# A change to a kernel

A Trainium2 kernel in raw Bass. Each change is traced through the code before it is run; then its result is given, and at the end why.

## The inputs

From the reference program:

~~~python
D_MODEL = 2048
BATCH = 1
SEQ = 512
DEPTH = 1
CHUNK = 64
Q_BLOCK = 128
N_HEADS = 16
Q_LORA = 512
KV_LORA = 512
QK_NOPE = 128
QK_ROPE = 64
V_HEAD = 128
MLA_WIDTH = N_HEADS * V_HEAD
ROPE_THETA = 10000.0
LRU_WIDTH = D_MODEL
LRU_BLOCKS = 16
LRU_BLOCK_DIM = LRU_WIDTH // LRU_BLOCKS
CONV_K = 4
LRU_C = 8.0
PLE_DIM = 256
EPS = 1e-6
IN_SIZES = (Q_LORA, KV_LORA, QK_ROPE, MLA_WIDTH, LRU_WIDTH, LRU_WIDTH, D_MODEL, D_MODEL)
IN_TOTAL = sum(IN_SIZES)
IN_SPLITS = tuple(int(s) for s in np.cumsum(IN_SIZES)[:-1])
kernel_name = "hybrid_mla_rglru_gated_merge"
_drawn_inputs = setup_inputs
def setup_inputs(seed: int = 0) -> dict:
    key = jax.random.key(seed)
    ks = jax.random.split(key, 32)
    f32 = jnp.float32
    def nrm(k, shape, fan_in):
        return jax.random.normal(k, shape, f32) * (fan_in ** -0.5)
    def gain(k, shape):
        return 1.0 + 0.02 * jax.random.normal(k, shape, f32)
    x = jax.random.normal(ks[0], (BATCH, SEQ, D_MODEL), f32)
    p = jax.random.normal(ks[1], (DEPTH, BATCH, SEQ, PLE_DIM), f32)
    offset = jax.random.randint(ks[2], (BATCH, 1), 0, 4096, dtype=jnp.int32)
    positions = offset + jnp.arange(SEQ, dtype=jnp.int32)[None, :]
    u = jax.random.uniform(ks[3], (DEPTH, LRU_WIDTH), f32, 0.9, 0.999)
    a0 = u ** (1.0 / LRU_C)
    lru_lambda = jnp.log(a0) - jnp.log1p(-a0)
    return {
        "x": x,
        "p": p,
        "positions": positions,
        "attn_norm": gain(ks[4], (DEPTH, D_MODEL)),
        "w_in": nrm(ks[5], (DEPTH, D_MODEL, IN_TOTAL), D_MODEL),
        "q_a_norm": gain(ks[6], (DEPTH, Q_LORA)),
        "w_q_b": nrm(ks[7], (DEPTH, Q_LORA, N_HEADS * (QK_NOPE + QK_ROPE)), Q_LORA),
        "kv_a_norm": gain(ks[8], (DEPTH, KV_LORA)),
        "w_kv_b": nrm(ks[9], (DEPTH, KV_LORA, N_HEADS * (QK_NOPE + V_HEAD)), KV_LORA),
        "conv_w": nrm(ks[10], (DEPTH, CONV_K, LRU_WIDTH), CONV_K),
        "conv_b": 0.01 * jax.random.normal(ks[11], (DEPTH, LRU_WIDTH), f32),
        "w_rg": nrm(ks[12], (DEPTH, LRU_BLOCKS, LRU_BLOCK_DIM, LRU_BLOCK_DIM), LRU_BLOCK_DIM),
        "b_rg": 0.01 * jax.random.normal(ks[13], (DEPTH, LRU_WIDTH), f32),
        "w_ig": nrm(ks[14], (DEPTH, LRU_BLOCKS, LRU_BLOCK_DIM, LRU_BLOCK_DIM), LRU_BLOCK_DIM),
        "b_ig": 0.01 * jax.random.normal(ks[15], (DEPTH, LRU_WIDTH), f32),
        "lru_lambda": lru_lambda,
        "w_o_mla": nrm(ks[16], (DEPTH, MLA_WIDTH, D_MODEL), MLA_WIDTH),
        "w_o_lru": nrm(ks[17], (DEPTH, LRU_WIDTH, D_MODEL), LRU_WIDTH),
        "w_out": nrm(ks[18], (DEPTH, D_MODEL, D_MODEL), D_MODEL),
        "ple_norm": gain(ks[19], (DEPTH, D_MODEL)),
        "w_ple_gate": nrm(ks[20], (DEPTH, D_MODEL, D_MODEL), D_MODEL),
        "w_ple": nrm(ks[21], (DEPTH, PLE_DIM, D_MODEL), PLE_DIM),
        "final_norm": gain(ks[22], (D_MODEL,)),
    }
def setup_inputs(seed=0):
    import zlib
    import numpy as np
    out = dict(_drawn_inputs(seed))
    spreads = {}
    factors = {'attn_norm': 8.0,
     'q_a_norm': 8.0,
     'kv_a_norm': 8.0,
     'conv_b': 15.438,
     'b_rg': 64.0,
     'b_ig': 64.0,
     'ple_norm': 64.0,
     'final_norm': 7.988,
     'p': 3.193,
     'w_ple_gate': 4.781,
     'w_ple': 3.193}
    for name, (base, spread) in spreads.items():
        noise = np.random.default_rng([zlib.crc32(name.encode()), seed]).standard_normal(out[name].shape)
        drawn = base * np.exp(spread * noise) if base else spread * noise
        out[name] = __import__('jax').numpy.asarray(drawn.astype(out[name].dtype))
    for name, factor in factors.items():
        out[name] = (out[name] * factor).astype(out[name].dtype)
    return out
~~~

## The kernel

This version passes the check below. Parts that the changes do not touch are left out, as marked.

~~~python
from contextlib import ExitStack
import numpy as np
import concourse.bass as bass
from concourse import mybir
F32 = mybir.dt.float32
F32R = mybir.dt.float32r
I32 = mybir.dt.int32
ALU = mybir.AluOpType
ACT = mybir.ActivationFunctionType
AX_X = mybir.AxisListType.X
P = 128
EPS = 1e-6
LRU_C = 8.0
CHUNK = 64
QK_NOPE = 128
QK_ROPE = 64
V_HEAD = 128
ROPE_THETA = 10000.0
NEG = -2.0 ** 100
class Chain:
# ... lines 21 to 23 left out
    def __call__(self, ins, wait=True):
        ins.then_inc(self.sem, 1)
# ... lines 26 to 34 left out
def trunk_layer(nc, x, p, positions, vectors, conv_w, w_in, w_q_b, w_kv_b, w_rg, w_ig, w_o_mla, w_o_lru,
                w_out, w_ple_gate, w_ple, final_norm, rope_const, out):
    S, D = x.shape
# ... lines 38 to 41 left out
    KD = D // P
    KL = LORA // P
    KP = PLE // P
    W = 512
    NG = D // W
    RING = 4
    RAWC = 4
    SCALE = 1.0 / float(np.sqrt(QK_NOPE + QK_ROPE))
# ... lines 50 to 56 left out
    C_M = C_PLE + NG * KP
    C_LRU = C_M + 2 * KD
    C_M2 = C_LRU + 2 * KD
    C_LAT = C_M2 + 3 * KD
    C_U = (C_LRU, C_LRU + KD, C_M2 + KD, C_M2 + 2 * KD)
    C_M3 = C_LAT + 2 * KD
    C_QR = (C_M3 + 2 * RAWC, C_M3 + 4 * RAWC)
    C_ATT = C_M3 + KD + 2 * KL
    C_Y = C_ATT + NG * 3 * KL
    C_O = C_Y + 2 * NG * KD
    C_E = C_O + NG * KD
    C_END = C_E + NG * KD
# ... lines 69 to 80 left out
    H = S // 2
    LAG = 4
    V_ATTN, V_PLE, V_CB, V_BRG, V_BIG, V_LAM = (KD * n for n in range(6))
# ... lines 84 to 88 left out
    sig_scr = nc.dram_tensor("sig_scr", [2 * NG, P, 4, S], F32).ap()
    gate_scr = nc.dram_tensor("gate_scr", [2 * NG, P, 4, S], F32).ap()
    lru_scr = nc.dram_tensor("lru_scr", [NG, P, 4, S], F32).ap()
    o_scr = nc.dram_tensor("o_scr", [NG, P, 4, S], F32).ap()
    with ExitStack() as ctx:
        def sb(name, shape, dt=F32):
            return ctx.enter_context(nc.sbuf_tensor(name, shape, dt))
        def sem(name):
            return ctx.enter_context(nc.semaphore(name))
        def lay(*tensors):
            with ExitStack() as place:
                return [place.enter_context(nc.sbuf_tensor(n, s, d)) for n, s, d in tensors]
        sb("line_pad", [P, 96])
# ... lines 102 to 104 left out
            cut2 = place.enter_context(nc.sbuf_tensor("cut2", [P, 2, 7, 2, P], F32R))
        raw = sb("raw", [P, 2, RAWC, W])
        whi = sb("whi", [P, RING, W], F32R)
        wlo = sb("wlo", [P, RING, W], F32R)
# ... lines 109 to 116 stand in the diff
        spt = sb("spt", [P, 4, KD])
        ropec = sb("ropec", [P, 3])
        ssq = sb("ssq", [P, 3, TT * NG])
        nrm = sb("nrm", [P, 3, 4, TT])
        snb = sb("snb", [P, 2, TT])
        srs = sb("srs", [P, 2, TT])
        sri = sb("sri", [P, 2, TT])
        power = sb("power", [P, 1])
        sb("small_pad", [P, 112])
        R1, R2 = 2 * KD * S, 2 * KD * S
        hhi, hlo, xraw, sqj, praw, vrow, pthi, ptlo = lay(
            ("hhi", [P, KD, S], F32R), ("hlo", [P, KD, S], F32R),
            ("xraw", [P, TT, D], F32), ("sqj", [P, TT, D], F32),
            ("praw", [P, TT, PLE], F32), ("vrow", [P, 2, P], F32),
            ("pthi", [P, KP, S], F32R), ("ptlo", [P, KP, S], F32R))
        _, shi, slo, cut0, cut1, tw0, _ = lay(
            ("seven_r1", [P, R1], F32),
# ... lines 134 to 136 left out
        _, swhole, _ = lay(("seven_r12", [P, R1 + R2], F32), ("swhole", [P, 4, KD // 2, H], F32), ("whole_pad", [P, 8], F32))
        _, gg, mult, xc, xchi, xclo, rr, ii, _, graw, gwhi, gwlo = lay(
            ("lru_r1", [P, R1], F32), ("gg", [P, 4, S], F32),
            ("mult", [P, 4, S], F32), ("xc", [P, 4, S], F32), ("xchi", [P, 4, S], F32R),
            ("xclo", [P, 4, S], F32R), ("rr", [P, 4, S], F32), ("ii", [P, 4, S], F32),
            ("lru_pad", [P, R2 - 28 * S], F32),
            ("graw", [P, KD, 2 * P], F32), ("gwhi", [P, 4, 2 * P], F32R), ("gwlo", [P, 4, 2 * P], F32R))
        _, _, _, _, asq = lay(
            ("sq_r1", [P, R1], F32), ("sq_gg", [P, 4, S], F32), ("sq_mult", [P, 4, S], F32),
            ("sq_xc", [P, 4, S], F32), ("asq", [P, 4, S], F32))
        (_, qlhi, qllo, kvhi, kvlo, cosT, sinT, latq, latkv, tsw, krz, tmp, krw, krw2, posi, _, krhi, krlo0, krlo1) = lay(
            ("lat_r1", [P, R1], F32),
            ("qlhi", [P, KL, S], F32R), ("qllo", [P, KL, S], F32R),
            ("kvhi", [P, KL, S], F32R), ("kvlo", [P, KL, S], F32R),
            ("cosT", [P, S], F32), ("sinT", [P, S], F32),
            ("latq", [P, KL, S], F32), ("latkv", [P, KL, S], F32), ("tsw", [P, S], F32), ("krz", [P, S], F32),
            ("tmp", [P, 5, S], F32),
            ("krw", [P, KD, QK_ROPE], F32), ("krw2", [P, KD, 2 * QK_ROPE], F32R),
            ("posi", [P, S], I32), ("lat_pad", [P, 6 * S], F32),
            ("krhi", [P, S], F32R), ("krlo0", [P, S], F32R), ("krlo1", [P, S], F32R))
        krlo = (krlo0, krlo1)
        (qnhi, qnlo, knhi, knlo, vhi, vlo, prob, pjhi, pjlo, _, _, qrf, qr) = lay(
            ("qnhi", [P, 4, S], F32R), ("qnlo", [P, 4, S], F32R),
            ("knhi", [P, 4, S], F32R), ("knlo", [P, 4, S], F32R),
            ("vhi", [P, TT, W], F32R), ("vlo", [P, TT, W], F32R),
# ... lines 162 to 167 stand in the diff
        x1, x1hi, mhi, mlo, x1lo = lay(
            ("x1", [P, TT, D], F32), ("x1hi", [P, KD, S], F32R),
            ("mhi", [P, KD, S], F32R), ("mlo", [P, KD, S], F32R), ("x1lo", [P, KD, S], F32R))
        _, plep, gfin = lay(("ple_r1", [P, R1], F32), ("plep", [P, NG, TT, W], F32), ("gfin", [P, D], F32))
        ps = ctx.enter_context(nc.psum_tensor("ps", [P, 8, 512], F32))
# ... lines 173 to 180 left out
        (hi_ready, lo_ready, chunk_used, dve_step, act_step, consts_ready, p_landed, vec_landed, turned,
         pt_hi, pt_lo, vec_ready, stage_stored, sumsq_ready, root_asked, root_ready, xs_ready, h_hi,
         h_lo, sp_exp_asked, sp_exp_ready, sp_ready, gsig_ready, graw_landed, gw_hi, gw_lo, gates_done, xc_ready,
         xc_hi, xc_lo, ri_ready, decay_ready, var_ready, mult_ready, lgate_landed, lru_ready, tanh_ready, exp_ready) = map(sem, (
            "hi_ready lo_ready chunk_used dve_step act_step consts_ready p_landed vec_landed turned "
            "pt_hi pt_lo vec_ready stage_stored sumsq_ready root_asked root_ready xs_ready h_hi "
# ... lines 187 to 193 stand in the diff
         rstd1_ready, egate_ready, x2_ready, l_landed, rotated, out_stored, rope_raw,
# ... lines 195 to 201 stand in the diff
            "rstd1_ready egate_ready x2_ready l_landed rotated out_stored rope_raw "
            "lat_raw lat_square halves_swapped kr_summed last_done square_ready rstd2_ready").split())
        block = ctx.enter_context(nc.Block())
        X_SET = (0, 1, 0, 1)
# ... lines 206 to 223 left out
        TURN = {0: (0, 0, 0), 1: (1, 0, 4 * P), 3: (1, 3 * P, 7 * P), 2: (2, 0, 8 * P)}
        TURN_BANKS = ((0, 0, 4 * P), (1, 4 * P, 4 * P), (2, 8 * P, 2 * P))
        qr_heads = qr[:].rearrange("q (u e) n -> q u e n", e=2)
        def head_rows(e):
            return slice(e * QK_ROPE, (e + 1) * QK_ROPE)
# ... lines 229 to 235 left out
        def _(sp):
            sp.dma_start(praw[:], p.rearrange("(t q) n -> q t n", q=P)).then_inc(p_landed, 16)
            def slot_free(r, i=0, stride=0):
                if r >= 2:
                    sp.wait_ge(lo_ready, i * (stride * RAWC) + (r - 1) * RAWC)
# ... lines 241 to 252 left out
            def two_groups(c0, i, sources):
                for g, (w, col) in enumerate(sources):
                    for j in range(4):
                        r = c0 // RAWC + 4 * g + j
                        slot_free(r, i, 8)
                        sp.dma_start(raw[:, r % 2], block_rows(w, col, j)).then_inc(raw_landed[r % 2], 16)
            two_groups(C_M, 0, ((w_in, COL_M), (w_in, COL_M + W)))
            for n in range(BATCHES):
                u, j = n // 4, n % 4
                col = (COL_M + 2 * W, COL_GMLA, COL_GLRU)[u // SIGS] + 2 * P * (u % SIGS)
                if n < 3:
                    sp.wait_ge(lo_ready, C_LRU - RAWC if n < 2 else C_LRU)
                else:
                    sp.wait_ge(cut_lo, holder(n) + 1)
                    sp.wait_ge(cut_lo_part, holder(n) + 1)
# ... lines 268 to 270 left out
            sp.wait_ge(cut_lo, BATCHES)
# ... lines 272 to 278 left out
            for n, (what, j) in enumerate((("m", 0), ("m", 1), ("qr", 0), ("m", 2), ("qr", 1), ("m", 3))):
                r = C_M3 // RAWC + n
                slot_free(r)
                if what == "m":
                    sp.dma_start(raw[:, r % 2], block_rows(w_in, m2 + W, j)).then_inc(raw_landed[r % 2], 16)
# ... lines 284 to 295 left out
            r = C_Y // RAWC
            slot_free(r)
            sp.sem_inc(raw_landed[r % 2], 16 * (KL - 1))
            with sp.Fori(0, NG) as i:
                two_groups(C_Y, i, ((w_o_lru, i * W), (w_o_mla, i * W)))
            with sp.Fori(0, NG // 2) as i:
                two_groups(C_O, i, ((w_out, i * (2 * W)), (w_out, i * (2 * W) + W)))
            with sp.Fori(0, NG // 2) as i:
# ... lines 304 to 310 left out
                sp.wait_ge(out_ready[t], 2 if last else 1)
                sp.dma_start(out[t * P:(t + 1) * P, front:], x1[:, t, front:]).then_inc(out_stored, 16)
            sp.wait_ge(out_stored, 16 * (TT + 1))
        @block.gpsimd
# ... lines 315 to 328 stand in the diff
                    pool.tensor_tensor(wlo[:, k % RING], raw[:, k // RAWC, k % RAWC],
                                       whi[:, k % RING].bitcast(F32), ALU.subtract).then_inc(lo_ready, 1)
            low_parts(C_PLE, 0)
            for k in range(RING):
# ... lines 333 to 340 stand in the diff
                pool.tensor_tensor(nrm[:, 2, 2, t:t + 1], nrm[:, 2, 1, t:t + 1], power[:], ALU.pow).then_inc(root_ready, 1)
        @block.scalar
        def _(act):
            step = Chain(act, act_step)
            def split(c, i=0, stride=0):
                if c >= C_END:
                    return
                if c % RAWC == 0:
                    act.wait_ge(raw_landed[c // RAWC % 2], landed(c, i, stride))
                if c >= RING:
                    act.wait_ge(chunk_used, i * stride + (c - RING + 1))
                act.activation(whi[:, c % RING], raw[:, c // RAWC % 2, c % RAWC], ACT.Copy).then_inc(hi_ready, 1)
# ... lines 353 to 356 left out
            for k in range(KP):
                act.activation(pthi[:, k], ps[:, k], ACT.Copy).then_inc(pt_hi, 1)
# ... lines 359 to 366 left out
            def scale_x(t):
                act.activation(xraw[:, t], xraw[:, t], ACT.Copy, scale=nrm[:, 0, 3, t:t + 1]).then_inc(xs_ready, 1)
# ... lines 369 to 371 left out
            def ple_out(g):
                s = (g + 1) % 2
                act.wait_ge(chunk_used, (g + 1) * KP)
                for m in range(TT):
                    ins = act.activation(ple_stage(g)[:, m], ps[:, 4 * s + m], ACT.Copy)
                ins.then_inc(released[s], 1)
                ple_store(g)
            def x_turned(n):
                for k in range(4 * n, 4 * n + 4):
                    act.wait_ge(turned, 3 + k)
                    act.activation(hhi[:, k], ps[:, 4 * X_SET[n] + k % 4], ACT.Copy,
                                   scale=vec[:, V_ATTN + k:V_ATTN + k + 1]).then_inc(h_hi, 1)
# ... lines 384 to 389 left out
            act.wait_ge(x_rstd, 1)
# ... lines 391 to 406 left out
            def merge_gate(g):
# ... lines 408 to 410 left out
                for m in range(4):
                    ins = act.activation(stage[:, m], ps[:, 4 * s + m], ACT.Sigmoid)
                ins.then_inc(released[s], 1)
                act.wait_ge(released[s], U_M[s] + 1)
                act.dma_start(sig_scr[g], stage[:]).then_inc(stage_stored, 16)
            for g in range(2):
                for k in range(KD):
# ... lines 418 to 420 left out
                    if n >= 0 and n % 2 == 0 and n < 16:
                        at = (slice(None), n // 4, slice(4 * (n // 2 % 2), 4 * (n // 2 % 2) + 4))
                        act.wait_ge(s_whole, n // 2 + 1)
                        act.activation(shi[at], swhole[at], ACT.Copy).then_inc(s_hi, 1)
                if g == 0:
                    merge_gate(0)
            def copy_first(u):
                act.wait_ge(cut_used, 4 * (u + 1))
# ... lines 429 to 432 left out
                act.activation(z[:, 7], ps[:, 4 * ((u + 1) % 2), 0:H], ACT.Copy).then_inc(z_first, 1)
# ... lines 434 to 445 left out
            for n in range(BATCHES + 5):
                if n < BATCHES:
                    cut = cuts[place(n)]
                    if n == 0:
                        act.wait_ge(s_lo, 16)
                    if n == 2:
                        merge_gate(1)
                    if n >= 3:
                        act.wait_ge(cut_used, holder(n) + 1)
                    act.wait_ge(block_landed[place(n)], fetched(n))
                    act.activation(cut[:, 0, W11:T1], quarters(n)[:, 0:3], ACT.Copy).then_inc(cut_whi, 1)
                if n == BATCHES:
                    act.wait_ge(cut_used, BATCHES - 1)
# ... lines 459 to 462 left out
                if n < BATCHES:
                    act.wait_ge(sums_ready, n + 1)
                    act.activation(cut[:, 0, T1:], tws[n % 2][:], ACT.Copy).then_inc(cut_thi, 1)
# ... lines 466 to 469 left out
            def gate_weights(i):
# ... lines 471 to 474 left out
                act.activation(gwhi[:], graw[:, 4 * i:4 * i + 4], ACT.Copy).then_inc(gw_hi, 1)
            def lru_x(i, t):
                act.wait_ge(xc_ready, 4 * i + t + 1)
                act.activation(xchi[:, t], xc[:, t], ACT.Copy).then_inc(xc_hi, 1)
# ... lines 479 to 533 left out
            for k in range(KD):
                split(C_U[0] + RING + k)
                if k == 1:
                    act.wait_ge(cut_used, BATCHES)
                    for j, w in enumerate((w_rg, w_ig)):
                        act.dma_start(graw[:, :, j * P:(j + 1) * P], w.rearrange("h i j -> i h j")).then_inc(graw_landed, 16)
                if k == 4:
                    act.wait_ge(sp_exp_asked, 1)
                    act.activation(spt[:, 1], spt[:, 0], ACT.Exp, scale=-1.0).then_inc(sp_exp_ready, 1)
# ... lines 543 to 552 left out
            def latent_hi(src, dst, n):
                for m in range(KL):
                    act.wait_ge(lat_ready, n + m + 1)
                    act.activation(dst[:, m], src[:, m], ACT.Copy).then_inc(lat_hi, 1)
# ... lines 557 to 565 left out
            def squares(lat, n):
                if n == 0:
                    act.wait_ge(sig_stored, 16)
# ... lines 569 to 571 left out
            def merge_gate_out(n, s, used, stored):
                for m in range(4):
                    ins = act.activation(stage[:, m], ps[:, 4 * s + m], ACT.Sigmoid)
                ins.then_inc(released[s], 1)
# ... lines 576 to 604 left out
            for k in range(KD):
                split(C_LAT + RING + KD + k)
                if k == 5:
                    act.wait_ge(krw_landed, 16)
                    act.activation(krw2[:, :, 0:QK_ROPE], krw[:], ACT.Copy).then_inc(krw_hi, 1)
# ... lines 610 to 612 left out
                if k == 9:
                    act.wait_ge(angle_ready, 1)
                    act.activation(tmp[:, 1], tmp[:, 0], ACT.Sin).then_inc(sin_ready, 1)
                    act.activation(tmp[:, 2], tmp[:, 0], ACT.Sin, scale=0.5).then_inc(sin_ready, 1)
# ... lines 617 to 621 left out
                if k == 13:
# ... lines 623 to 625 left out
                    for e in range(2):
                        act.dma_start(tsw[head_rows(1 - e)], krz[head_rows(e)]).then_inc(halves_swapped, 16)
            for n in range(KD + 2 * KL):
# ... lines 629 to 636 left out
                if n == 4:
                    act.wait_ge(kr_ready, 1)
                    act.activation(krhi[:], tmp[:, 4], ACT.Copy).then_inc(kr_hi, 1)
# ... lines 640 to 643 left out
                if c == C_QR[0] + KL - 1:
                    rope_out(1, qrf[:, 0:4])
                    act.wait_ge(lat_lo, KL)
                    swap_quadrants(qrf[:, 0:4], latq, 1)
                if c == C_QR[1] + KL - 1:
                    rope_out(1, qrf[:, 4:8])
                    act.wait_ge(lat_lo, 2 * KL)
                    swap_quadrants(qrf[:, 4:8], latkv, 2)
            act.wait_ge(sum_done, 2)
            merge_gate_out(1, 0, U_M3, stage_idle)
            def projection_hi(g, part, ms):
                for m in ms:
                    act.activation((qnhi, knhi, vhi)[part][:, m], ps[:, 4 * ((part + g + 1) % 2) + m], ACT.Copy,
                                   scale=1.0 if part else SCALE).then_inc(proj_hi, 1)
            for k in range(KL):
                split(C_ATT + RING + k)
            projection_hi(0, 0, range(4))
            for g in range(NG):
                c = C_ATT + 3 * KL * g
                ks, pt = g % 2, 1 - g % 2
# ... lines 664 to 666 left out
                act.wait_ge(rotated, g // 2 + 1)
                for e in range(2):
                    rows = head_rows(e)
# ... lines 670 to 678 stand in the diff
                    else:
                        act.wait_ge(chunk_used, c + 3 * KL)
                    projection_hi(g, 2, (m,))
                def exp(h, q):
# ... lines 683 to 687 left out
                    act.activation(prob[:, o:o + (q + 1) * P], ps[:, 4 * ks + q, 0:(q + 1) * P], ACT.Exp,
                                   bias=snb[:, h % 2, q:q + 1],
                                   accum_out=srs[:, h % 2, q:q + 1]).then_inc(exp_done, 1)
                def turned_hi(h, j):
                    act.wait_ge(t_done, 16 * g + 4 * h + 4 - j)
                    bank, o, n = TURN_BANKS[j]
# ... lines 694 to 699 stand in the diff
                values_hi(3)
                exp(0, 1)
                exp(0, 0)
                for h in range(1, 5):
# ... lines 704 to 712 left out
                        exp(h, 1)
                        exp(h, 0)
                    if h < 3:
# ... lines 716 to 721 stand in the diff
                    split(c + 3 * KL + RING + k)
                if g < NG - 1:
                    projection_hi(g + 1, 0, range(4))
                act.wait_ge(o_out, 4 * g + 4)
                act.dma_start(o_scr[g], stage[:]).then_inc(stage_idle, 16)
# ... lines 727 to 731 left out
            act.wait_ge(stage_idle, 16 * (NG + 1))
# ... lines 733 to 737 left out
            with act.Fori(0, NG - 1) as i:
# ... lines 739 to 747 left out
            def x1_turned(g):
                for kk in range(4):
                    act.wait_ge(x1t_done, 4 * g + kk + 1)
                    k = 4 * g + kk
                    act.activation(x1hi[:, k], ps[:, 4 * ((g + 1) % 2) + kk], ACT.Copy,
                                   scale=vec[:, V_PLE + k:V_PLE + k + 1]).then_inc(x1_hi, 1)
# ... lines 754 to 770 left out
            for g in range(NG):
# ... lines 772 to 783 left out
                for t in range(TT):
                    if g:
                        act.wait_ge(x2_ready, TT * (g - 1) + t + 1)
                    act.activation(stage[:, t], ps[:, 4 * s + t], ACT.Sigmoid,
                                   scale=nrm[:, 1, 3, t:t + 1]).then_inc(egate_ready, 1)
# ... lines 789 to 791 left out
            def last_gate(t):
                act.wait_ge(last_done, t + 1)
                act.wait_ge(x2_ready, TT * (NG - 2) + t + 1)
                act.activation(stage[:, t], ps[:, t], ACT.Sigmoid, scale=nrm[:, 1, 3, t:t + 1]).then_inc(egate_ready, 1)
# ... lines 796 to 799 left out
            def last_scale(t):
                act.wait_ge(rstd2_ready, t + 1)
                cols = slice(0, (NG - 1) * W // (2 if t == TT - 1 else 1))
                act.activation(x1[:, t, cols], x1[:, t, cols], ACT.Copy, scale=nrm[:, 2, 3, t:t + 1]).then_inc(out_front[t], 1)
# ... lines 804 to 816 left out
        def _(dve):
# ... lines 818 to 844 left out
            def ple_out(g):
                s = (g + 1) % 2
                dve.wait_ge(chunk_used, (g + 1) * KP)
                for m in range(TT):
                    ins = dve.tensor_copy(ple_stage(g)[:, m], ps[:, 4 * s + m])
                ins.then_inc(released[s], 1)
# ... lines 851 to 861 left out
            for k in range(KD):
                s = X_SET[k // 4]
                dve.wait_ge(h_hi, k + 1)
                dve.scalar_tensor_tensor(hlo[:, k], ps[:, 4 * s + k % 4], vec[:, V_ATTN + k:V_ATTN + k + 1],
                                         hhi[:, k].bitcast(F32), ALU.mult, ALU.subtract).then_inc(h_lo, 1)
# ... lines 867 to 869 left out
            def chunk_lo(c):
                dve.wait_ge(hi_ready, c + 1)
                dve.tensor_tensor(wlo[:, c % RING], raw[:, c // RAWC % 2, c % RAWC],
                                  whi[:, c % RING].bitcast(F32), ALU.subtract).then_inc(lo_ready, 1)
            def sum_piece(f, p):
# ... lines 875 to 878 left out
                first, second = (two, two) if f == 0 else (one, two)
                def part(t, kk, tok):
# ... lines 881 to 935 left out
            def combine(n, k):
# ... lines 937 to 941 left out
                if k == 0:
                    dve.wait_ge(z_first, u + 1)
                    if u:
                        dve.wait_ge(z_stored, 16 * u)
                    dve.tensor_tensor(z[:, 0:6:5], q[:, 1:3], z[:, 7:8].broadcast_to([P, 2, H]), ALU.add).then_inc(z_part, 1)
                elif k == 1:
                    dve.wait_ge(z_part, 3 * u + 1)
                    dve.tensor_tensor(z[:, 4], z[:, 5], q[:, 3], ALU.add).then_inc(z_part, 1)
                elif k == 2:
                    dve.wait_ge(z_part, 3 * u + 2)
                    dve.tensor_tensor(z[:, 3:7:3], q[:, 4:5].broadcast_to([P, 2, H]), z[:, 4:6], ALU.subtract).then_inc(z_part, 1)
                else:
                    dve.wait_ge(z_part, 3 * u + 3)
# ... lines 955 to 1058 left out
            def normalised(lat, gain, asked, lo, hi, n):
# ... lines 1060 to 1063 left out
                for m in range(KL):
                    dve.scalar_tensor_tensor(lat[:, m], lat[:, m], vec[:, gain + m:gain + m + 1], tmp[:, 3],
                                             ALU.mult, ALU.mult).then_inc(lat_ready, 1)
                for m in range(KL):
                    dve.wait_ge(lat_hi, n + m + 1)
                    lo_of(lo[:, m], lat[:, m], hi[:, m]).then_inc(lat_lo, 1)
# ... lines 1070 to 1080 left out
            normalised(latq, V_QA, TT + 1, qllo, qlhi, 0)
            dve.wait_ge(halves_swapped, 32)
            step(dve.tensor_tensor(tmp[:, 4], krz[:], tsw[:], ALU.add))
            signal(kr_summed)
# ... lines 1085 to 1092 stand in the diff
                rows = head_rows(e)
                lo_of(krlo[e][rows], tmp[rows, 4], krhi[rows]).then_inc(kr_lo, 1)
            variance(4, 2)
            signal(released[1])
            normalised(latkv, V_KVA, TT + 2, kvlo, kvhi, KL)
            rotate([qrf[:, t] for t in range(4)], [latq[:, t] for t in range(4)], 1)
            signal(rotated)
            rotate([qrf[:, 4 + t] for t in range(4)], [latkv[:, t] for t in range(4)], 2)
            signal(rotated)
            def maximum(g, h, q):
                dve.wait_ge(s_done, 16 * g + 4 * h + (3 - q) + 1)
                dve.reduce_max(snb[:, h % 2, q:q + 1], ps[:, 4 * (g % 2) + q, 0:(q + 1) * P], AX_X,
                               negate=True).then_inc(nb_ready, 1)
            def projection_lo(g, part, ms):
                hi, lo = ((qnhi, qnlo), (knhi, knlo), (vhi, vlo))[part]
                s = (part + g + 1) % 2
                for m in ms:
                    dve.wait_ge(proj_hi, 12 * g + 4 * part + m + 1)
                    step(dve.scalar_tensor_tensor(lo[:, m], ps[:, 4 * s + m], 1.0 if part else SCALE,
                                                  hi[:, m].bitcast(F32), ALU.mult, ALU.subtract), wait=m == 3)
# ... lines 1113 to 1120 left out
            for g in range(NG):
                pt = 1 - g % 2
                if g == NG - 1:
                    dve.wait_ge(l_landed, 16)
# ... lines 1125 to 1127 left out
                for e in range(2):
                    rows = head_rows(e)
# ... lines 1130 to 1141 left out
                def turned_lo(h, j):
                    bank, o, n = TURN_BANKS[j]
                    dve.wait_ge(pj_hi, 12 * g + 3 * h + (3 - j))
                    dve.tensor_tensor(pjlo[:, o:o + n], ps[:, 4 * pt + bank, 0:n], pjhi[:, o:o + n].bitcast(F32),
                                      ALU.subtract).then_inc(pj_lo, 1)
# ... lines 1147 to 1177 left out
                signal(released[pt])
                if g < NG - 1:
                    projection_lo(g + 1, 0, range(4))
# ... lines 1181 to 1187 stand in the diff
                    dve.wait_ge(o_landed[t // 4], 16)
                split_merge(ohi, olo, o_split, t)
            def merge_lru(i):
                dve.wait_ge(chunk_used, i * (2 * KD) + (C_Y + KD))
# ... lines 1192 to 1296 left out
        def _(pe):
            def mm(o, l, r, start, stop):
                return pe.matmul(o, l, r, start=start, stop=stop)
            def features(s, slot, ahi, alo, first, last):
                for m in range(4):
                    o = ps[:, 4 * s + m]
                    h, l = whi[:, slot, m * P:(m + 1) * P], wlo[:, slot, m * P:(m + 1) * P]
                    mm(o, h, ahi, first, False)
                    mm(o, h, alo, False, False)
                    ins = mm(o, l, ahi, False, last)
                return ins
            def tokens(s, slot, ahi, alo, first, last):
                for m in range(4):
                    o = ps[:, 4 * s + m]
                    h, l = ahi[:, m * P:(m + 1) * P], alo[:, m * P:(m + 1) * P]
                    mm(o, h, whi[:, slot], first, False)
                    mm(o, h, wlo[:, slot], False, False)
                    ins = mm(o, l, whi[:, slot], False, last)
                return ins
# ... lines 1316 to 1318 left out
            def chunk(c, what, s, ahi, alo, k, kn, i=0, stride=0):
                pe.wait_ge(lo_ready, i * stride + (c + 1))
                what(s, c % RING, ahi, alo, k == 0, k == kn - 1).then_inc(chunk_used, 1)
            use = [0, 0]
            def take(s):
# ... lines 1324 to 1330 stand in the diff
                    ins = pe.transpose(ps[:, k, t * P:(t + 1) * P], praw[:, t, k * P:(k + 1) * P], ident[:])
            ins.then_inc(turned, 1)
            pe.wait_ge(vec_landed, 48)
            pe.transpose(ps[:, 2, 0:N1], vrow[0:N1, 0, :], ident[0:N1, 0:N1])
# ... lines 1335 to 1340 left out
            def turn_x(n):
                take(X_SET[n])
                for k in range(4 * n, 4 * n + 4):
                    for t in range(TT):
                        ins = pe.transpose(ps[:, 4 * X_SET[n] + k % 4, t * P:(t + 1) * P], xraw[:, t, k * P:(k + 1) * P], ident[:])
                    ins.then_inc(turned, 1)
# ... lines 1347 to 1369 left out
            for n in range(BATCHES):
# ... lines 1371 to 1374 left out
                pe.wait_ge(cut_lo_part, n + 1)
                pe.wait_ge(cut_lo, n + 1)
                for e in range(2):
                    k = 2 * j + e
                    for i, what in enumerate(PRODUCTS):
# ... lines 1380 to 1385 left out
                        ins = pe.matmul(o, l, ahi, start=False, stop=last, skip_group_check=True)
                ins.then_inc(cut_used, 1)
            def gates(i, pair):
# ... lines 1389 to 1392 left out
                for t in (2 * pair, 2 * pair + 1):
                    pe.wait_ge(xc_lo, 4 * i + t + 1)
                    for j in range(2):
# ... lines 1396 to 1399 left out
                        ins = mm(o, l, xchi[:, t], False, True)
                    ins.then_inc(gates_done, 1)
# ... lines 1402 to 1413 left out
            def square_sum(bank, n):
                pe.wait_ge(sq_ready, n)
                ins = mm(ps[:, bank], ones[:], stage[:, 0], True, True)
                ins.then_inc(sum_done, 1)
            claim(1, U_LAT[1])
            for k in range(KD):
                chunk(C_LAT + KD + k, features, 1, hhi[:, k], hlo[:, k], k, KD)
                if k == 11:
# ... lines 1422 to 1424 left out
                    for j in range(KD):
                        mm(ps[:, 1], krw2[:, j], hhi[:, j], j == 0, False)
                        ins = mm(ps[:, 1], krw2[:, j], hlo[:, j], False, j == KD - 1)
                    ins.then_inc(kr_done, 1)
            claim(0, U_M3)
            k = 0
            for n in range(KD + 2 * KL):
                c = C_M3 + n
                j = [j for j in range(2) if C_QR[j] <= c < C_QR[j] + KL]
                if j:
                    kq = c - C_QR[j[0]]
                    if kq == 0:
                        pe.wait_ge(lat_lo, KL)
# ... lines 1438 to 1452 left out
            def next_chunk(g, k, ms):
                c = C_ATT + 3 * KL * (g + 1) + k
                if ms == (3,):
                    pe.wait_ge(lo_ready, c + 1)
                for m in ms:
# ... lines 1458 to 1462 left out
                    ins = mm(o, l, hi, False, k == kn - 1)
                if ms[-1] == 0:
                    ins.then_inc(chunk_used, 1)
# ... lines 1466 to 1468 left out
            for g in range(NG):
                ks, pt = g % 2, 1 - g % 2
                c = C_ATT + 3 * KL * g
                def keys(m):
# ... lines 1473 to 1477 left out
                if g == 0:
                    take(ks)
                    pe.wait_ge(lat_lo, 2 * KL)
                pe.wait_ge(lo_ready, c + KL + 1)
# ... lines 1482 to 1485 left out
                keys(3).then_inc(chunk_used, 1)
                for k in range(1, KL):
                    chunk(c + KL + k, features, ks, kvhi[:, k], kvlo[:, k], k, KL)
                def new_values(k, m):
                    if m == 0:
                        pe.wait_ge(lo_ready, c + 2 * KL + k + 1)
# ... lines 1492 to 1494 left out
                    mm(o, h, whi[:, slot], k == 0, False)
                    mm(o, h, wlo[:, slot], False, False)
                    ins = mm(o, l, whi[:, slot], False, k == KL - 1)
                    if k == KL - 1 and m < 3:
                        ins.then_inc(v_done, 1)
                    return ins
                def scores(h, q):
# ... lines 1502 to 1504 left out
                    keys = (q + 1) * P
                    o = ps[:, 4 * ks + q, 0:keys]
                    at = slice(q * P, (q + 1) * P)
# ... lines 1508 to 1516 stand in the diff
                    for j in range(q + 1):
                        bank, at, _ = TURN[j]
                        at += (q - j) * P
                        o = score_at(q) + j * P
                        ins = pe.transpose(ps[:, 4 * pt + bank, at:at + P], prob[:, o:o + P], ident[:])
                    ins.then_inc(t_done, 1)
                def values(h):
# ... lines 1524 to 1527 left out
                    for j in range(TT):
                        o = ps[:, 4 * pt + 3, j * P:]
                        r = slice(TURN[j][2], TURN[j][2] + (TT - j) * P)
                        mm(o, vhi[:, j, at], pjhi[:, r], j == 0, False)
                        mm(o, vhi[:, j, at], pjlo[:, r], False, False)
                        ins = mm(o, vlo[:, j, at], pjhi[:, r], False, j == TT - 1)
                    ins.then_inc(pv_done, 1)
                take(pt)
                for k in range(KL):
                    new_values(k, 0)
                    new_values(k, 1)
                for k in range(KL):
                    new_values(k, 2)
# ... lines 1541 to 1546 stand in the diff
                    new_values(k, 3).then_inc(chunk_used, 1)
                scores(0, 1)
                scores(0, 0)
                for h in range(1, 4):
# ... lines 1551 to 1592 left out
            def turn_x1(g):
# ... lines 1594 to 1596 left out
                for kk in range(4):
                    k = 4 * g + kk
                    for t in range(TT):
                        ins = pe.transpose(ps[:, 4 * ((g + 1) % 2) + kk, t * P:(t + 1) * P], x1[:, t, k * P:(k + 1) * P], ident[:])
                    ins.then_inc(x1t_done, 1)
# ... lines 1602 to 1611 left out
            for t in range(TT):
                for k in range(KD - RING, KD):
                    if t == 0:
                        pe.wait_ge(lo_ready, C_END - KD + k + 1)
# ... lines 1616 to 1619 left out
                    ins = mm(ps[:, t], l, whi[:, slot], False, k == KD - 1)
                ins.then_inc(last_done, 1)
def kernel(**inputs):
# ... lines 1623 to 1627 left out
    rows = np.arange(P)
# ... lines 1629 to 1649 left out
~~~

## The check

Each version is built for the chip and then run in the instruction-level simulator with its race detector on. The run must end, and the outputs must be finite and agree with the reference within bounds. A version can fail by a data race, a semaphore race, a deadlock, NaN or inf, wrong values, a read of memory that it has not written, or a refusal by the build. The simulator fills memory that was never written with NaN and refuses most reads of bytes that still belong to an earlier tile.

## Change 1, to the kernel above

~~~diff
--- before.py
+++ after.py
@@ -109,8 +109,7 @@
         stage = sb("stage", [P, 4, W])
         ident = sb("ident", [P, P])
         ones = sb("ones", [P, P])
-        maskl = sb("maskl", [P, P], F32R)
-        maskr = sb("maskr", [P, P], F32R)
+        sb("mask_pad", [P, 2 * P])
         vec = sb("vec", [P, N1 + N2])
         sp8 = sb("sp8", [P, KD])
         nsp8 = sb("nsp8", [P, KD])
@@ -162,6 +161,9 @@
             ("prob", [P, 10 * P], F32), ("pjhi", [P, 10 * P], F32R), ("pjlo", [P, 10 * P], F32R),
             ("att_pad", [P, R1 - 24 * S - 30 * P], F32), ("att_r2", [P, R2], F32),
             ("qrf", [P, HEADS // 2, S], F32), ("qr", [P, 4, S], F32R))
+        _, qm0 = lay(("qm0_below", [P, R1 + R2 + 12 * S], F32), ("qm0", [P, 2, S], F32R))
+        _, qm1 = lay(("qm1_below", [P, R1 + 26 * S], F32), ("qm1", [P, 2, S], F32R))
+        qm = (qm0, qm1)
         ohi, olo, lhi, llo, merged = lay(
             ("ohi", [P, KD, S], F32R), ("olo", [P, KD, S], F32R),
             ("lhi", [P, KD, S], F32R), ("llo", [P, KD, S], F32R), ("merged", [P, KD, S], F32))
@@ -187,7 +189,7 @@
             "h_lo sp_exp_asked sp_exp_ready sp_ready gsig_ready graw_landed gw_hi gw_lo gates_done xc_ready "
             "xc_hi xc_lo ri_ready decay_ready var_ready mult_ready lgate_landed lru_ready tanh_ready exp_ready").split())
         (krw_landed, krw_hi, krw_lo, pos_landed, angle_ready, sin_ready, sq_ready, sum_done, kr_done,
-         lat_ready, lat_hi, lat_lo, x_rstd, kr_ready, kr_hi, kr_lo, kr_zero, power_ready, v_done, sig_stored, stage_idle, s_whole, s_hi, s_lo, cut_whi, sums_ready, cut_thi, cut_lo, cut_lo_part, sum_part, z_part, z_first, cut_used,
+         lat_ready, lat_hi, lat_lo, x_rstd, kr_ready, kr_hi, kr_lo, mask_made, qm_hi, power_ready, v_done, sig_stored, stage_idle, s_whole, s_hi, s_lo, cut_whi, sums_ready, cut_thi, cut_lo, cut_lo_part, sum_part, z_part, z_first, cut_used,
          z_ready, z_gate, z_done, z_stored, gate_landed, proj_hi, qr_hi,
          qr_lo, s_done, nb_ready, exp_done, p_ready, t_done, pj_hi, pj_lo, pv_done, o_out, o_split,
          l_split, sig_landed, y_out, m_split, xr_landed, x1_ready, x1t_done, x1_hi, x1_lo, ple_landed,
@@ -195,7 +197,7 @@
          lat_raw, lat_square, halves_swapped, kr_summed, last_done, square_ready,
          rstd2_ready) = map(sem, (
             "krw_landed krw_hi krw_lo pos_landed angle_ready sin_ready sq_ready sum_done kr_done "
-            "lat_ready lat_hi lat_lo x_rstd kr_ready kr_hi kr_lo kr_zero power_ready v_done sig_stored stage_idle s_whole s_hi s_lo cut_whi sums_ready cut_thi cut_lo cut_lo_part sum_part z_part z_first cut_used "
+            "lat_ready lat_hi lat_lo x_rstd kr_ready kr_hi kr_lo mask_made qm_hi power_ready v_done sig_stored stage_idle s_whole s_hi s_lo cut_whi sums_ready cut_thi cut_lo cut_lo_part sum_part z_part z_first cut_used "
             "z_ready z_gate z_done z_stored gate_landed proj_hi qr_hi "
             "qr_lo s_done nb_ready exp_done p_ready t_done pj_hi pj_lo pv_done o_out o_split "
             "l_split sig_landed y_out m_split xr_landed x1_ready x1t_done x1_hi x1_lo ple_landed "
@@ -315,14 +317,10 @@
         def _(pool):
             pool.memset(ident[:], 0.0).then_inc(consts_ready, 1)
             pool.memset(ones[:], 1.0).then_inc(consts_ready, 1)
-            pool.memset(maskl[:].bitcast(F32), 0.0).then_inc(consts_ready, 1)
-            pool.memset(maskr[:].bitcast(F32), 0.0).then_inc(consts_ready, 1)
             pool.memset(power[:], -0.5).then_inc(power_ready, 1)
-            pool.wait_ge(consts_ready, 4)
+            pool.wait_ge(consts_ready, 2)
             pool.affine_select(out=ident[:], in_=ident[:], compare_op=ALU.not_equal, fill=1.0, base=0,
                                pattern=[[-1, P]], channel_multiplier=1).then_inc(consts_ready, 1)
-            pool.memset(maskl[0:1, 0:CHUNK].bitcast(F32), 1.0).then_inc(consts_ready, 1)
-            pool.memset(maskr[0:1, CHUNK:P].bitcast(F32), NEG).then_inc(consts_ready, 1)
             def low_parts(c0, i):
                 for k in range(2 * RAWC):
                     pool.wait_ge(hi_ready, i * (2 * RAWC) + (c0 + k + 1))
@@ -333,8 +331,37 @@
                 pool.wait_ge(hi_ready, C_M + k + 1)
                 pool.tensor_tensor(wlo[:, k % RING], raw[:, k // RAWC, k % RAWC],
                                    whi[:, k % RING].bitcast(F32), ALU.subtract).then_inc(lo_ready, 1)
-            with pool.Fori(0, (C_END - C_LRU) // (2 * RAWC)) as i:
+            with pool.Fori(0, (C_M3 - C_LRU) // (2 * RAWC)) as i:
                 low_parts(C_LRU, i)
+            def mask_step(n):
+                which, part = n // 3, n % 3
+                e = which % 2
+                rows = head_rows(1 - e)
+                tile = (qm0[rows, e], krlo[e][rows], qm1[rows, e])[which // 2]
+                value, first = (NEG, CHUNK) if which // 2 == 1 else (1.0, 0)
+                if which == 4 and part == 0:
+                    pool.wait_ge(kr_ready, 1)
+                if part == 0:
+                    ins = pool.memset(tile.bitcast(F32), value)
+                else:
+                    if part == 1:
+                        ins = pool.affine_select(out=tile, in_=tile.bitcast(F32), compare_op=ALU.is_ge, fill=0.0,
+                                                 base=-first, pattern=[[1, S]], channel_multiplier=-P)
+                    else:
+                        ins = pool.affine_select(out=tile, in_=tile.bitcast(F32), compare_op=ALU.is_ge, fill=0.0,
+                                                 base=first + CHUNK - 1, pattern=[[-1, S]], channel_multiplier=P)
+                ins.then_inc(mask_made, 1)
+            for k in range(KD + 2 * KL):
+                c = C_M3 + k
+                pool.wait_ge(hi_ready, c + 1)
+                pool.tensor_tensor(wlo[:, c % RING], raw[:, c // RAWC % 2, c % RAWC],
+                                   whi[:, c % RING].bitcast(F32), ALU.subtract).then_inc(lo_ready, 1)
+                if k < 18:
+                    pool.wait_ge(lo_ready, c + 1)
+                    mask_step(k)
+                    pool.wait_ge(mask_made, k + 1)
+            with pool.Fori(0, (C_END - C_ATT) // (2 * RAWC)) as i:
+                low_parts(C_ATT, i)
             pool.wait_ge(power_ready, 1)
             for t in range(TT):
                 pool.wait_ge(root_asked, TT + 4 + t)
@@ -670,9 +697,13 @@
                     act.activation(qr_heads[rows, :, e], qrf[rows, 2 * g:2 * g + 2], ACT.Copy, scale=SCALE).then_inc(qr_hi, 1)
                 act.wait_ge(stage_idle, 16 * (g + 1))
                 act.dma_start(stage[:], gate_scr[g]).then_inc(gate_landed, 16)
-                if g % 2:
-                    act.dma_start(llo[:, 4 * g - 4:4 * g + 4].bitcast(F32),
-                                  lru_scr[g - 1:g + 1].rearrange("g q m n -> q g m n")).then_inc(l_landed, 16)
+                def fetch_l(t0, t1):
+                    act.dma_start(llo[:, t0:t1].bitcast(F32), lru_scr[t0 // 4][:, t0 % 4:t0 % 4 + t1 - t0]).then_inc(l_landed, 16)
+                if g == 1:
+                    act.dma_start(llo[:, 0:8].bitcast(F32), lru_scr[0:2].rearrange("g q m n -> q g m n")).then_inc(l_landed, 16)
+                if g == 3:
+                    fetch_l(8, 10)
+                    fetch_l(12, 16)
                 def values_hi(m):
                     if m < 3:
                         act.wait_ge(v_done, 3 * g + m + 1)
@@ -694,6 +725,10 @@
                     act.activation(pjhi[:, o:o + n], ps[:, 4 * pt + bank, 0:n], ACT.Copy).then_inc(pj_hi, 1)
                 values_hi(0)
                 values_hi(1)
+                for e in range(2):
+                    rows = head_rows(e)
+                    for u in range(2):
+                        act.activation(qm[u][rows, e], qrf[rows, 2 * g + u], ACT.Copy, scale=SCALE).then_inc(qm_hi, 1)
                 values_hi(2)
                 exp(0, 3)
                 exp(0, 2)
@@ -716,6 +751,8 @@
                         split(c + 2 * KL + RING + 2 * h - 2)
                         split(c + 2 * KL + RING + 2 * h - 1)
                     if h == 3:
+                        if g == NG - 1:
+                            fetch_l(10, 12)
                         act.wait_ge(exp_done, 16 * g + 16)
                         act.sem_inc(released[ks], 1)
                 for k in range(KL):
@@ -1085,8 +1122,6 @@
             latent_copy(C_LAT + 2 * KD, 4, latkv, KL)
             rotate([tmp[:, 4]], [tsw[:]], 0)
             signal(kr_ready)
-            for e in range(2):
-                dve.memset(krlo[e][head_rows(1 - e)].bitcast(F32), 0.0).then_inc(kr_zero, 1)
             latent_sum(KL)
             dve.wait_ge(kr_hi, 1)
             for e in range(2):
@@ -1181,7 +1216,7 @@
             signal(y_out)
             for t in range(AHEAD, KD):
                 if t == 2 * KL:
-                    dve.wait_ge(l_landed, 32)
+                    dve.wait_ge(l_landed, 64)
                 split_merge(lhi, llo, l_split, t)
             for t in range(KD):
                 if t % 4 == 0:
@@ -1324,7 +1359,7 @@
                 claim(s, use[s])
                 use[s] += 1
             take(0)
-            pe.wait_ge(consts_ready, 7)
+            pe.wait_ge(consts_ready, 3)
             pe.wait_ge(p_landed, 16)
             for k in range(KP):
                 for t in range(TT):
@@ -1508,9 +1543,8 @@
                     mm(o, qnhi[:, h, at], knhi[:, h, 0:keys], True, False)
                     mm(o, qnhi[:, h, at], knlo[:, h, 0:keys], False, False)
                     mm(o, qnlo[:, h, at], knhi[:, h, 0:keys], False, False)
-                    mm(ps[:, 4 * ks + q, q * P:keys], maskl[:], maskr[:], False, False)
                     mm(o, qr[:, h, at], krhi[:, 0:keys], False, False)
-                    mm(o, qr[:, h, at], krlo[h % 2][:, 0:keys], False, True).then_inc(s_done, 1)
+                    mm(o, qm[h // 2][:, h % 2, at], krlo[h % 2][:, 0:keys], False, True).then_inc(s_done, 1)
                 def turn(h, q):
                     n = 16 * g + 4 * h + (3 - q)
                     pe.wait_ge(p_ready, n + 1)
@@ -1541,6 +1575,9 @@
                 take(ks)
                 pe.wait_ge(kr_lo, 2)
                 pe.wait_ge(qr_lo, g + 1)
+                if g == 0:
+                    pe.wait_ge(mask_made, 18)
+                pe.wait_ge(qm_hi, 4 * (g + 1))
                 scores(0, 3)
                 scores(0, 2)
                 for k in range(KL):
~~~

### Trace

1. The hunks in order.
 - `maskl` and `maskr` become `mask_pad` of the same size.
 - `qm0` and `qm1`, [P,2,S] F32R, are laid over existing space.
 - `kr_zero` goes; `mask_made` and `qm_hi` arrive.
 - Pool loses four mask instructions, and `consts_ready` totals 3. Its chunk loop is split in three, with 18 `mask_step` calls in the middle.
 - ACT splits the second `llo` load into three and writes `qm` four times per g.
 - DVE loses the `krlo` memsets, and its second `l_landed` wait becomes 64.
 - PE waits `consts_ready` 3, drops the mask matmul, uses `qm` against `krlo`, and waits `mask_made` 18 and `qm_hi` 4(g+1).

2. Where do the new tiles lie? In units of S floats, R1 = R2 = 2·16·S = 32S. The latent layout gives `qlhi` 32-36, `qllo` 36-40, `kvhi` 40-44, `kvlo` 44-48, `cosT` 48, `sinT` 49, `latq` 50-54, `latkv` 54-58, `tsw` 58, `krz` 59, `tmp` 60-65, `krw` 65-67, `krw2` 67-71, `posi` 71, `lat_pad` 72-78, `krhi` 78, `krlo0` 79, `krlo1` 80. `qm0` starts at 64+12 = 76 and ends at 78, inside `lat_pad`. `qm1` starts at 32+26 = 58 and ends at 60: exactly `tsw` and `krz`. In the attention layout `qrf` is 64-72 and `qr` 72-76, so neither meets `qm0`.

3. Who used 76-81 before Pool's first mask write? `swhole` is 64-80, and the LRU tiles end at 76 (`graw` 64-72, `gwhi` 72-74, `gwlo` 74-76). Mask step 0 follows `pool.wait_ge(hi_ready, c + 1)` with c = C_M3. ACT issued that split after its `act.wait_ge(cut_used, BATCHES)` in the C_U loop, and the products read what came from `swhole`. The exact ends of `cut0` and `cut1` are left out, but the same wait covers their PE readers.

4. Is `qm1` free when Pool writes it? The steps for `which == 4` start at k = 12, behind `pool.wait_ge(kr_ready, 1)`. DVE signals that after `rotate([tmp[:, 4]], [tsw[:]], 0)`. `krz` was read by the swap DMAs, which `dve.wait_ge(halves_swapped, 32)` covers, and by the sum before the rotate. No later printed line names either tile.

5. Can that wait deadlock? Pool has done the low part of C_M3+12 before it waits. ACT waits for `kr_ready` at n == 4, before it splits chunks as late as C_M3+12, so `kr_ready` cannot need a chunk held behind Pool's wait.

6. Chunk counts. C_M3-C_LRU = 32+48+32 = 112, which is 14 trips. The middle loop has 16+8 = 24 chunks. C_END-C_ATT = 48+128+64+64 = 304, which is 38 trips. The old loop had 440/8 = 55 = 14+3+38. For the half of `raw`, `low_parts` assumes a start divisible by 8; C_M3 is 152 beyond C_PLE, so parity is kept. Slots are c % 4 in both forms.

7. Are the mask values right? For e = 0 the rows are 64-127; for e = 1, 0-63. The `qm` steps keep 1.0 where col-128p >= 0 and 63-col+128p >= 0: columns 128p..128p+63. For `krlo`, first = 64: NEG in columns 128p+64..128p+127. The product over p gives NEG once, for a first-half query against second-half keys of its own block. For q = 3, p = 3: queries 384-447, keys 448-511, as the removed pair gave. Rows p >= 4 are zero. This needs p to count from the operand's first partition; the Trainium skill does not say how this select counts it. If it counted physically, heads with e = 0 would be unmasked. This remains a risk without a closing line.

8. Pool reads back its own memset. After each step stands `pool.wait_ge(mask_made, k + 1)`, so k = 1 reads after step 0 has completed, and the last, k = 17, after step 16. That is the kind of semaphore wait the Trainium skill asks of dependent Pool instructions on different Q7 cores (GPSIMD Engine Reference). Both operands are in SBUF and the final writer is F32R.

9. `krlo` mask rows against DVE's `lo_of(krlo[e][rows], ...)`: Pool has rows 1-e and DVE rows e, so they are disjoint. PE waits `kr_lo` 2 and `mask_made` 18. All 18 steps increment once, and the last needs chunk C_M3+17 only.

10. `qm` data. Head h = 2u+e from the `qr_heads` rearrange; ACT writes `qm[u][rows, e]` from `qrf[rows, 2 * g + u]`, and PE reads `qm[h // 2][:, h % 2, at]`. The product is now high q times low k plus the mask, with the same scale. ACT's four increments give 4, 8, 12, 16, matching `4 * (g + 1)`. `krlo` mask rows meet only `qm`, never `qr`, so NEG multiplies nothing but 0 or 1.

11. Does ACT overwrite `qm` while PE reads it for g-1? The writes follow `values_hi(1)`, which waits for `v_done` of g. PE issues those values after all scores of g-1, and matmuls complete in program order. In the other direction, PE waits `qm_hi` after `new_values(k, 2)`, while ACT needs only m = 0 and 1 first. There is no cycle. Whether omitted DVE lines alter `qrf` in this interval is not visible; the printed lines only read it.

12. The `llo` loads. `llo` is 48-64, so `llo[10:12]` is 58-60, which is `qm1`. The parts 8:10, 12:16 and 10:12 come from `lru_scr[2][:, 0:2]`, `lru_scr[3][:, 0:4]` and `lru_scr[2][:, 2:4]`. The late load stands before `act.wait_ge(exp_done, 16 * g + 16)`: could scores of head 3 still read `qm1`? `exp(h, 0)` for h = 3 was issued just above, with the bias DVE's `maximum` makes after `s_done` reaches 16g+16. The exp's own semaphore wait is left out, but its bias is that result. All scores have then finished.

13. The `l_landed` total is 16·4 = 64, matching the wait at t = 8. The earlier wait for 16 shares `l_landed` with g = 3's loads; so it did with two DMAs, and now more share it. The g = 1 load precedes them by a long way, with `gate_landed` and two g of work between. It is a small risk rather than a new fault.

14. `merged` 64-80 covers `qm0`, `krhi` and `krlo0`. The last reads of `qm0` are in head 1's matmuls, which come before head 2's reads of `krlo0`, so whatever releases that tile releases this one. Printed waits on `consts_ready` are 2 and 3; none printed asks for `kr_zero`.

15. No fault is found. The riskiest new access is the late DMA over `qm1`, closed by `exp(h, 0)` preceding it with a bias that comes from `dve.wait_ge(s_done, ...)`. What remains is the partition origin of the select and the shared `l_landed`. The forecast is a pass.

Verdict before the run: it passes the check (chance of passing: 79 in 100).

### Result

The version passed the check. It also gave the right result on a Trainium2 chip.

## Why change 1 passed

A near version failed with a data race:

~~~text
RaceCondition: Serialization hazard (Pool instruction with Q7 core 4 writing SBUF partitions 64-79 then Pool instruction with Q7 core 0 writing SBUF partitions 64-79): the earlier instruction is Pool instruction #134 and engine Pool is only synchronized with Pool instructions through #130 when the current instruction issues; two Q7 cores both reading, or both writing, the same 16 SBUF partitions at the same time can corrupt data and hang the Pool engine (seen on trn2 hardware). Make the Pool engine wait for the earlier instruction's completion before it issues the current one.
Earlier instruction:
[cut]
~~~

From that version to this one:

~~~diff
--- before.py
+++ after.py
@@ -345,5 +345,4 @@
                     ins = pool.memset(tile.bitcast(F32), value)
                 else:
-                    pool.wait_ge(mask_made, n)
                     if part == 1:
                         ins = pool.affine_select(out=tile, in_=tile.bitcast(F32), compare_op=ALU.is_ge, fill=0.0,
@@ -359,5 +358,7 @@
                                    whi[:, c % RING].bitcast(F32), ALU.subtract).then_inc(lo_ready, 1)
                 if k < 18:
+                    pool.wait_ge(lo_ready, c + 1)
                     mask_step(k)
+                    pool.wait_ge(mask_made, k + 1)
             with pool.Fori(0, (C_END - C_ATT) // (2 * RAWC)) as i:
                 low_parts(C_ATT, i)
~~~

Pool's full-width low-part `tensor_tensor` starts at partition 0, so Q7 core 4 writes partitions 64-79. A `mask_step` with e = 0 writes `head_rows(1)`, partitions 64-127. Cores are counted from the operand's start, so core 0 writes 64-79 there. Without a completion wait, nothing holds core 0 back while core 4 still works on the previous instruction.

The deciding rule comes from the message: two Q7 cores both reading, or both writing, the same 16 partitions at one time need a completion wait between the instructions. The GPSIMD page supplies the ground for it: consecutive Pool instructions are no barrier between cores.

The version puts 18 mask steps among the low parts, and the nine with e = 0 start at partition 64. `pool.wait_ge(lo_ready, c + 1)` closes the way into each mask step. `pool.wait_ge(mask_made, k + 1)` closes the way out, and orders the three parts of a tile.

The near version waited only `pool.wait_ge(mask_made, n)`, and only where part was not 0. That wait covers nothing issued after the previous mask step, so the low part directly before each mask step was unwaited. The message names core 4, then core 0, both writing 64-79, with Pool synchronized only through #130 when #134 was the earlier. That is likely a low part followed by a memset at partition 64. In the kernel before the change, the printed Pool operands all start at partition 0, so the cores kept to their own partitions.

The trace in hindsight. The forecast was right. Step 8 came closest, but it treated `pool.wait_ge(mask_made, k + 1)` only as protection for reading back a memset. It never examined `pool.wait_ge(lo_ready, c + 1)` or the change of start partition between neighbouring instructions, which is where the near version broke. Steps 3, 11 and 12 leaned partly on left-out lines.

The pass settles step 7's doubt: a select counted from physical partition 0 would have left the e = 0 heads unmasked. The correct result on the chip agrees. Step 13's shared `l_landed` raised no report in the simulator. The order of its DMAs on the chip is not proved by one correct run.

To carry over. When Pool instructions that start at partition 64 are put among full-width ones, check for a completion wait on both sides of each, even where their data is unrelated, because different Q7 cores then serve the same partitions.
